# A change to a kernel

A Trainium2 kernel in Tile. Each change is traced through the code before it is run; then its result is given, and at the end why.

## The inputs

From the reference program:

~~~python
D_MODEL = 1024
BATCH = 1
SEQ = 512
DEPTH = 1
D_MIX = D_MODEL
D_GROUP = D_MIX // 4
HEAD_DIM = 64
N_HEADS = D_GROUP // HEAD_DIM
Q_BLOCK = 128
RWKV_LORA = 32
CONV_WIDTH = 4
LRU_C = 8.0
RMS_EPS = 1e-6
GN_EPS = 64e-5
N_RWKV_SHIFT = 3 * D_GROUP + 2 * RWKV_LORA
N_IN = 14 * D_GROUP + N_HEADS + 2 * RWKV_LORA
DEPTH_2 = 2
GRID_W = 64
CTX_LEN = 256
N_MIXERS = 4
GROUP_W = D_MODEL // N_MIXERS
MIX_W = N_MIXERS * GROUP_W
N_FOURIER = GROUP_W // HEAD_DIM
N_DIFF = GROUP_W // HEAD_DIM
DIFF_QK = HEAD_DIM // 2
DIFF_V = HEAD_DIM
N_NA = GROUP_W // HEAD_DIM
NA_KH_MAX = 8
NA_KW = 16
N_GMLP = GROUP_W // HEAD_DIM
CHUNK = 128
D_FF = 2816
CONV_W = 3
ROPE_BASE = 10000.0
EPS = 1e-6
IN_W = GROUP_W + 3 * GROUP_W + 3 * GROUP_W + 2 * GROUP_W
_drawn_inputs = setup_inputs
def setup_inputs(seed=0):
    out = dict(first_inputs(seed))
    for name, value in second_inputs(seed + 1).items():
        if name != "x":
            out[name + "_2"] = value
    return out
def setup_inputs(seed=0):
    import zlib
    import numpy as np
    out = dict(_drawn_inputs(seed))
    spreads = {}
    factors = {'rwkv_w2': 8.0,
     'rwkv_a0': 4.527,
     'rwkv_a2': 4.866,
     'rwkv_k_k': 4.205,
     'rwkv_k_a': 3.335,
     'rwkv_ln_g': 4.309,
     'rwkv_ln_b': 8.0,
     'lru_b_a': 8.0,
     'lru_b_x': 8.0,
     'g_mix_2': 8.0,
     'g_ffn_2': 6.663,
     'diff_qn_2': 8.0,
     'diff_kn_2': 8.0,
     'diff_lam_2': 8.0,
     'diff_subln_2': 64.0,
     'na_qn_2': 8.0,
     'na_kn_2': 8.0,
     'na_rpb_2': 64.0,
     'gmlp_norm_2': 8.0,
     'gmlp_b_2': 8.0,
     'ffn_conv_b_2': 7.089}
    for name, (base, spread) in spreads.items():
        noise = np.random.default_rng([zlib.crc32(name.encode()), seed]).standard_normal(out[name].shape)
        drawn = base * np.exp(spread * noise) if base else spread * noise
        out[name] = jnp.asarray(drawn.astype(out[name].dtype))
    for name, factor in factors.items():
        out[name] = (out[name] * factor).astype(out[name].dtype)
    return out
~~~

## The kernel

This version passes the check below. Parts that the changes do not touch are left out, as marked.

~~~python
import math
from contextlib import ExitStack, contextmanager
import numpy as np
import concourse.bass as bass
import concourse.tile as tile
from concourse import mybir
F32 = mybir.dt.float32
F32R = mybir.dt.float32r
BF16 = mybir.dt.bfloat16
AF = mybir.ActivationFunctionType
ALU = mybir.AluOpType
AX = mybir.AxisListType
P = 128
D = 1024
KT = 8
N = 512
NC_ = 256
G = 256
H = 4
DFF = 2816
NFF = 22
FF_CHUNKS = ((0, 6), (6, 6), (12, 5), (17, 5))
NEG = -1e30
KW0 = math.exp(-0.5)
RMS_EPS = 1e-6
GN_EPS = 64e-5
WIN0 = (0, 8, 24, 32)
W_BUFS = dict(wr=3, wh=2, wl=2)
N_BUFS = 5
K_A, K_B = 2, 3
B_ORDER = "rw sq st fq fo lr ad ga"
M_ORDER = ("d0 a0 n0 e1 d1 na a1 gm fo", "d0 a0 n0 e1 d1 na a1 gm fo")
B_LANES = dict(rw=18, at=5, qkv=9, wa=4)
M_LANES = dict(d=6, na=4)
M_BANKS = dict(dz=3, da="dz", nz=2, nf="nz", dt=1, nt="dt", ft="dt")
C1 = dict(norm_g=8, mu=7, w0=2, a0=2, k_k=2, k_a=2, r_k=2, ln_g=2, ln_b=2,
          conv0=2, conv1=2, conv2=2, conv3=2, conv_b=2, b_a=2, b_x=2, lam=2,
          final_g=8, b_forget=1)
C2 = dict(b_ada=48, g_mix=8, g_ffn=8, fc0=44, fc1=44, fc2=44, fcb=44, subln=1, nqn=1, nkn=1, gn=2)
R2 = dict(dqn=32, dkn=32, dlam=128)
def _offsets(spec):
    off, o = {}, 0
    for k, n in spec.items():
        off[k] = (o, n)
        o += n
    return off, o
C1_OFF, C1_N = _offsets(C1)
C2_OFF, C2_N = _offsets(C2)
R2_OFF, R2_N = _offsets(R2)
class Stream:
    def __init__(self, name, n, xd, idx, off):
        self.name, self.n, self.nt, self.idx, self.off = name, n, n // P, idx, off
        self.xd = xd
        self.x = self.y = self.r1 = None
class Kern:
    def __init__(self, ctx, tc, a, out, taps=None):
        self.ctx, self.tc, self.nc, self.a, self.out = ctx, tc, tc.nc, a, out
        self.taps = taps or {}
        self.uid = 0
        pool = lambda name, **k: ctx.enter_context(tc.tile_pool(name=name, bufs=1, **k))
        self.cp = pool("const")
        self.xp = pool("xp")
        self.hp = pool("hp")
        self.wp = pool("wp")
        self.sm = pool("sm")
        self.np = pool("np")
        self.psm = pool("psm", space=bass.MemoryType.PSUM)
        self.dp = pool("dp", space=bass.MemoryType.DRAM)
        self.lane = "n"
        self.weng, self.late = None, False
        self.ntag = "mm"
    def nm(self, s="t"):
        self.uid += 1
        return f"{s}{self.uid}"
    @contextmanager
    def phase(self, name, banks, lanes):
        with self.tc.tile_pool(name="ps_" + name, bufs=1, space=bass.MemoryType.PSUM, reuse_waits="tile") as psp, \
                self.tc.tile_pool(name="wk_" + name, bufs=1, reuse_waits="tile") as work:
            self.psp, self.work, self.banks, self.lanes = psp, work, banks, lanes
            yield
    def ps(self, shape, tag):
        if tag == "ff":
            self.uid += 1
            tag = "mm" if self.uid % 4 == 0 else tag
        if isinstance(self.banks.get(tag), str):
            tag = self.banks[tag]
        if tag == "mm":
            return self.psm.tile(shape, F32, name=self.nm("ps"), tag="mm", bufs=2)
        return self.psp.tile(shape, F32, name=self.nm("ps"), tag=tag, bufs=self.banks[tag])
    def t2(self, n=512):
        if self.lane == "n":
            t = self.np.tile([P, 512], F32, name=self.nm("t2"), tag="t2", bufs=N_BUFS)
        else:
            t = self.work.tile([P, 512], F32, name=self.nm("t2"), tag="t2" + self.lane, bufs=self.lanes[self.lane])
        return t if n == 512 else t[:, :n]
    def small(self, shape, dt=F32, tag=None, bufs=8):
        return self.sm.tile(shape, dt, name=self.nm("sm"), tag=tag or "sm" + self.lane, bufs=bufs)
    def dma(self, out, in_):
        if out.dtype == F32R:
            out = out.bitcast(F32)
        if in_.dtype == F32R:
            in_ = in_.bitcast(F32)
        self.nc.sync.dma_start(out, in_)
    def tap(self, name, src):
        if name in self.taps:
            self.nc.sync.dma_start(self.taps[name], src)
    def copy(self, out, in_):
        self.nc.any.tensor_copy(out, in_)
    def split(self, hi, lo, src, eng=None):
        self.nc.scalar.copy(hi, src)
        (eng or self.nc.vector).tensor_tensor(lo, src, hi.bitcast(F32), ALU.subtract)
    def weights(self, dram, nk):
        w, parts = nk * P, []
        for q in range(2):
            raw, hi, lo = (self.wtile(t, F32 if t == "wr" else F32R)[:, :w] for t in ("wr", "wh", "wl"))
            self.dma(raw, dram[:, q * w : (q + 1) * w])
            self.split(hi, lo, raw, self.weng)
            parts.append((hi, lo))
        return parts
    def wtile(self, tag, dt=F32):
        return self.wp.tile([P, 1024], dt, name=self.nm(tag), tag=tag, bufs=W_BUFS[tag])
# ... lines 122 to 141 left out
    def proj_b(self, dram, groups, tag="mm", at=None):
        nc = self.nc
        parts = self.weights(dram, KT)
        def step(bank, lhs, b, i, k, start, stop):
            fh, fl = lhs[2 * b + i]
            hi, lo = parts[k // 4]
            wh, wl = (t[:, (k % 4) * 256 : (k % 4 + 1) * 256] for t in (hi, lo))
            nc.tensor.matmul(bank[:, i], fh(k), wh, start=start, stop=False)
            nc.tensor.matmul(bank[:, i], fh(k), wl, start=False, stop=False)
            nc.tensor.matmul(bank[:, i], fl(k), wh, start=False, stop=stop)
        for q, (lhs, evac) in enumerate(groups):
            lhs = lhs() if callable(lhs) else lhs
            nb = len(lhs) // 2
            if at is not None:
                banks = [self.ps([P, 2, 256], tag) for _ in range(nb)]
                for k in range(KT):
                    if q == 0 and k in at:
                        at[k]()
                    for b in range(nb):
                        for i in range(2):
                            step(banks[b], lhs, b, i, k, k == 0 and i == 0, k == KT - 1 and i == 1)
                for b in range(nb):
                    evac(b, banks[b])
                continue
            for b in range(nb):
                bank = self.ps([P, 2, 256], tag)
                for i in range(2):
                    for k in range(KT):
                        step(bank, lhs, b, i, k, k == 0, k == KT - 1)
                evac(b, bank)
    def rsqrt(self, v, new):
        nc = self.nc
        y, t = new(), new()
        nc.scalar.activation(t, v, AF.Ln)
        nc.scalar.activation(y, t, AF.Exp, scale=-0.5)
        nc.vector.tensor_tensor(t, y, y, ALU.mult)
        nc.vector.scalar_tensor_tensor(t, v, -0.5, t, ALU.mult, ALU.mult)
        nc.vector.scalar_tensor_tensor(y, t, 1.5, y, ALU.add, ALU.mult)
        return y
    def rstd_small(self, ss, scale, eps, post=1.0):
        m = ss.shape[1]
        new = lambda: self.small([P, 16])[:, :m]
        v = new()
        self.nc.vector.tensor_scalar(v, ss, scale, eps, ALU.mult, ALU.add)
        y = self.rsqrt(v, new)
        if post != 1.0:
            self.nc.vector.tensor_scalar_mul(y, y, post)
        return y
    def consts(self):
        nc, cp, a = self.nc, self.cp, self.a
        ld = lambda key, shape, src=None: self._ld(cp, key, shape, src)
        self.ident = ld("ident", [P, P])
        self.c1 = ld("cols1", [P, C1_N])
        self.ones = cp.tile([P, P], F32, name="ones")
        nc.vector.memset(self.ones, 1.0)
        self.zero = cp.tile([P, 1], F32, name="zero")
        nc.vector.memset(self.zero, 0.0)
        self.hsum = ld("hsum", [P, P])
        self.caus = cp.tile([P, 2, P], BF16, name="caus")
        self.identb = cp.tile([P, P], BF16, name="identb")
        nc.vector.tensor_copy(self.identb, self.ident)
        self.identr = cp.tile([P, P], F32R, name="identr")
        nc.vector.tensor_copy(self.identr, self.ident)
    def consts2(self):
        cp = self.cp
        self.cs64 = self._ld(cp, "cs64", [P, 256])
    def _ld(self, pool, key, shape, src=None, name=None):
        t = pool.tile(shape, F32, name=name or key)
        self.dma(t, self.a[key] if src is None else src)
        return t
    def col1(self, key, j=0):
        o, n = C1_OFF[key]
        return self.c1[:, o + j : o + j + 1]
    def add_sq(self, s, k, key="ss", scale=1.0):
        sq = self.t2(s.n)
        self.nc.scalar.activation(sq, s.x[:, k, :], AF.Square, scale=scale)
        if k == 0:
            setattr(s, key, sq)
        else:
            acc = getattr(s, key)
            self.nc.vector.tensor_tensor(acc, acc, sq, ALU.add)
    def mean_sq(self, s, sums):
        nc = self.nc
        ss = self.ps([P, 4], self.ntag)[:, : s.nt]
        for t in range(s.nt):
            nc.tensor.matmul(ss[:, t : t + 1], sums[:, t * P : (t + 1) * P], self.ones[:, 0:1], start=True, stop=True)
        v = self.small([P, 4])[:, : s.nt]
        nc.vector.tensor_scalar(v, ss, 1.0 / D, RMS_EPS, ALU.mult, ALU.add)
        return v
    def spread(self, s, r):
        tp = self.ps([P, s.n], self.ntag)
        for t in range(s.nt):
            self.nc.tensor.matmul(tp[:, t * P : (t + 1) * P], r[:, t : t + 1].to_broadcast([P, P]), self.ident,
                                  start=True, stop=True)
        out = self.t2(s.n)
        self.copy(out, tp)
        return out
    def rstd(self, s):
        self.rstd_a(s)
        self.rstd_b(s)
    def rstd_a(self, s):
        s.rt = self.rsqrt(self.mean_sq(s, s.ss), lambda: self.small([P, 4])[:, : s.nt])
    def rstd_b(self, s):
        s.r = self.spread(s, s.rt)
    def norm_split(self, s, gcol, hH, hL, mcol=None):
        nc = self.nc
        for k in range(KT):
            t = self.t2(s.n)
            nc.vector.scalar_tensor_tensor(t, s.x[:, k, :], gcol(k), s.r, ALU.mult, ALU.mult)
            if mcol is None:
                self.split(hH[:, k, :], hL[:, k, :], t)
            else:
                nc.scalar.activation(hH[:, k, :], t, AF.Identity, bias=mcol(k))
                nc.vector.scalar_tensor_tensor(hL[:, k, :], t, mcol(k), hH[:, k, :].bitcast(F32),
                                               ALU.add, ALU.subtract)
    def xy(self, s):
        pool = self.xp if s.n == N else self.cxp
        return pool.tile([P, KT, s.n], F32, name=self.nm("xy"), tag="xy" + s.name, bufs=1)
    def load_x(self, s):
        s.x = self.xy(s)
        for k in range(0, KT, 2):
            self.dma(s.x[:, k : k + 2], s.xd[:, k : k + 2])
        for k in range(KT):
            self.add_sq(s, k)
    def store_x(self, s):
        s.xd = self.dp.tile([P, KT, s.n], F32, name=self.nm("xd"), tag="xd" + s.name, bufs=2)
        for k in range(0, KT, 2):
            self.dma(s.xd[:, k : k + 2], s.x[:, k : k + 2])
    def res(self, s, d):
        t = self.t2(s.n)
        self.dma(t, s.xd[:, d])
        return t
    def h_tiles(self, n, s="x"):
        pool = self.hp if n == N else self.cxp
        hH = pool.tile([P, KT, n], F32R, name=self.nm("hH"), tag="hH" + s, bufs=1)
        hL = pool.tile([P, KT, n], F32R, name=self.nm("hL"), tag="hL" + s, bufs=1)
        return hH, hL
    def transpose(self, out, in_):
        k = in_.partition_size() if hasattr(in_, "partition_size") else in_.shape[0]
        self.nc.tensor.transpose(out, in_, self.ident[:k, :k])
    def first_block(self, s, con, filler):
# ... lines 283 to 304 left out
        self.cxp = self.ctx.enter_context(self.tc.tile_pool(name="cxp", bufs=1))
# ... lines 306 to 312 left out
        def con_norm():
            self.rstd_b(con)
            self.modulated(con, 0, 0)
        for c, step in enumerate((lambda: self.load_x(con), lambda: self.rstd_a(con), con_norm, None)):
            def ev(j, q, acc, c=c):
                d = 2 * c + j
                nc.vector.tensor_tensor(x[:, d, :], self.res(s, d), acc, ALU.add)
                self.add_sq(s, d)
                self.add_sq(s, d, "sg", self.col1("final_g", d))
# ... lines 322 to 342 left out
    def final_norm(self, s):
        s.r1 = self.spread(s, s.r1)
        for k in range(KT):
            self.nc.vector.scalar_tensor_tensor(s.x[:, k, :], s.x[:, k, :], self.col1("final_g", k), s.r1,
                                                ALU.mult, ALU.mult)
        self.store_x(s)
    def gates(self, which):
        for row, c in which:
            def ev(j, s, acc, row=row):
                g = self.t2()
                self.nc.scalar.activation(g, acc, AF.Silu)
                y = self.y[:, row + j, :]
                self.nc.vector.tensor_tensor(y, y, g, ALU.mult)
            self.proj_a(self.a["win1"][c], [self.hx], ev)
    def qkv(self, cq, ck, cv):
        nc, a = self.nc, self.a
        self.lane = "qkv"
        qt, kt, v = ([self.t2() for _ in range(2)] for _ in range(3))
        self.proj_a(a["win1"][cq], [self.hx],
                    lambda j, s, acc: nc.scalar.activation(qt[j], acc, AF.Copy, scale=0.125))
        self.proj_a(a["win1"][ck], [self.hx], lambda j, s, acc: self.copy(kt[j], acc))
        self.proj_b(a["win1"][cv], [(self.lhs_x, lambda b, bank: self.copy(
            v[b].rearrange("p (i d) -> p i d", i=2), bank))])
        rows = lambda t, h: t[h // 2][h % 2 * 64 : h % 2 * 64 + 64]
        return (lambda h: rows(qt, h)), (lambda h: rows(kt, h)), lambda i: v[i // 2][:, (i % 2) * 256 : (i % 2) * 256 + 256]
    def flip(self, p, nk, tag):
        tp = self.ps([P, 512], tag)
        for kt in range(nk):
            self.transpose(tp[:, kt * P : (kt + 1) * P], p[:, kt * P : (kt + 1) * P])
        pt = self.t2()
        self.copy(pt[:, : nk * P], tp[:, : nk * P])
        return pt
    def pv_pair(self, pts, vals, g, out, grid=None, tag="at"):
        acc = self.ps([P, P], tag)
        for kt, v in enumerate(vals):
            for i in range(2):
                h = 2 * g + i
                self.nc.tensor.matmul(acc[64 * i : 64 * i + 64, :], v[:, h * 64 : h * 64 + 64],
                                      pts[i][:, kt * P : (kt + 1) * P], start=(kt == 0), stop=(kt == len(vals) - 1))
        self.copy(out, acc if grid is None else grid(acc))
    def fox(self, qkv):
        nc = self.nc
        qp, kt, v = qkv
        self.lane = "at"
        for qt in range(4):
            nk = (qt + 1) * P
            pts = []
            for h in range(H):
# ... lines 391 to 396 left out
                m, sums = self.small([P, 1]), self.small([P, 1])
                nc.vector.tensor_reduce(m, z[:, :nk], AX.X, ALU.max, negate=True)
                p = self.t2(nk)
                nc.scalar.activation(p, z[:, :nk], AF.Exp, bias=m, accum_out=sums)
                nc.vector.reciprocal(sums, sums)
                nc.vector.tensor_scalar(p, p, sums, None, ALU.mult)
                pts.append(self.flip(p, qt + 1, "at"))
# ... lines 404 to 406 left out
    def stick(self, qkv):
# ... lines 408 to 410 left out
        for qt in range(4):
            nk = (qt + 1) * P
            pts = []
            for h in range(H):
# ... lines 415 to 419 left out
                keep = self.t2(nk)
                nc.scalar.activation(keep, z[:, :nk], AF.Sigmoid, scale=-1.0)
                nc.scalar.activation(beta, z[:, :nk], AF.Sigmoid)
                nc.vector.tensor_tensor_scan(keep[:, ::-1], keep[:, ::-1],
# ... lines 424 to 429 left out
    def rwkv(self):
# ... lines 431 to 437 left out
        masks = work.tile([P, 704], BF16, name="masks")
# ... lines 439 to 448 left out
        def shift(acc, i):
            t = self.t2()
            nc.scalar.activation(t, acc, AF.Copy, scale=omu[:, i : i + 1])
            nc.vector.scalar_tensor_tensor(t[:, 1:N], acc[:, 0 : N - 1], self.col1("mu", i), t[:, 1:N],
                                           ALU.mult, ALU.add)
            return t
        low = {}
        def ev_low(j, s, acc):
# ... lines 457 to 459 left out
            else:
# ... lines 461 to 470 left out
                self.cumr = self.work.tile([P, 512], F32R, name="cumr")
# ... lines 472 to 477 left out
        fs = {}
        for key, c, i0 in (("r", 8, 0), ("k", 9, 2), ("v", 10, 4)):
            def ev(j, s, acc, key=key, i0=i0):
                fs[key, j] = shift(acc, i0 + j)
# ... lines 482 to 484 left out
    def rwkv_pair(self, hp, r, k, v, low, lora, gmask, lmask):
# ... lines 486 to 489 left out
        big = lambda tag, dt=F32, bufs=1: work.tile([P, 8, P], dt, name=self.nm(tag), tag=tag, bufs=bufs)
        kk = self.t2()
        nc.scalar.activation(kk, k, AF.Copy, scale=col("k_k"))
# ... lines 493 to 518 left out
        nc.scalar.activation(fac, fac, AF.Exp, scale=-KW0)
# ... lines 520 to 523 left out
        nc.scalar.activation(ea, sg, AF.Exp, scale=-KW0)
        er = self.t2()
        nc.scalar.activation(er, cs, AF.Exp, scale=-KW0)
        eb = cs
        nc.scalar.activation(eb, cs, AF.Exp, scale=KW0)
# ... lines 529 to 538 left out
        ar = work.tile([P, 4, 2, P], F32, name=self.nm("ar"), tag="ar", bufs=1)
# ... lines 540 to 555 left out
        gb = work.tile([P, 8, 2, P], F32, name=self.nm("gb"), tag="gb", bufs=1)
# ... lines 557 to 559 left out
        for h in range(2):
            c = slice(h * 64, h * 64 + 64)
            ga = t4(self.t2())
            for src in (be, ka):
                for b in range(0, 4, 2):
# ... lines 565 to 568 left out
                    u = slice(4 * h + b, 4 * h + b + 2)
                    if src is be:
                        nc.vector.tensor_tensor(gb[:, u], g, gm(2), ALU.mult)
                    else:
# ... lines 573 to 579 left out
        cu = work.tile([P, 8, 64], F32, name=self.nm("cu"), tag="cu", bufs=1)
        cl = work.tile([P, 8, 64], F32, name=self.nm("cl"), tag="cl", bufs=1)
# ... lines 582 to 587 left out
        def prod(lhs, rhs):
            out = self.ps([P, 4, 64], "rw")
            for b in range(4):
                for q in halves:
                    nc.tensor.matmul(out[q, b], lhs[q, b], rhs(q, b), start=True, stop=True)
            return out
        gd = [work.tile([P, 4, 64], F32, name=self.nm("gd"), tag="gd", bufs=2) for _ in range(2)]
# ... lines 595 to 614 left out
        for h, us in enumerate(hs):
# ... lines 616 to 623 left out
            for b in range(4):
                nc.tensor.matmul(px[lo, b], xx[hi, b], cu[hi, 4 * h + b], start=True, stop=True)
            nc.scalar.activation(up[lo, us, hi], px[lo], AF.Copy, scale=-1.0)
        up0 = self.ps([P, 4, 2, 64], "rw")
        for h in range(2):
            for b in range(4):
                nc.tensor.matmul(up0[:, b, h], up[:, 4 * h + b], z[:, b, h], start=True, stop=True)
        u0 = self.t2().rearrange("p (b h i) -> p b h i", b=4, h=2)
        nc.scalar.activation(u0, up0, AF.Copy, scale=-1.0)
        atp = self.ps([P, 4, P], "rw")
        for h in range(2):
# ... lines 635 to 637 left out
        at = self.t2().rearrange("p (b t) -> p b t", b=4)
        nc.scalar.activation(at, atp, AF.Copy, scale=-1.0)
        yt = self.t2()
        y4 = yt.rearrange("p (b h i) -> p b h i", b=4, h=2)
        st = None
        for b in range(4):
            if st is None:
                u = u0[:, 0]
            else:
                upz = self.ps([P, 2, 64], "rw")
                nc.tensor.matmul(upz, at[:, b, :], st, start=True, stop=True)
                u = work.tile([P, 2, 64], F32, name=self.nm("u"), tag="u", bufs=2)
                nc.vector.tensor_tensor(u, u0[:, b], upz, ALU.add)
            if b < 3:
# ... lines 652 to 655 left out
                sn = work.tile([P, P], F32, name=self.nm("sn"), tag="sn", bufs=3)
                if st is None:
                    nc.vector.scalar_tensor_tensor(sn, sp, fac[:, b : b + 1], self.hsum, ALU.mult, ALU.mult)
                else:
# ... lines 660 to 662 left out
            for h in range(2):
                un = 4 * h + b
                nc.tensor.matmul(yp[:, h], gk[:, un], tk("v", h, b), start=(h == 0), stop=False)
                nc.tensor.matmul(yp[:, h], gb[:, un, 1, :], u[:, h], start=False, stop=(h == 1 and st is None))
            if st is not None:
                nc.tensor.matmul(yp.rearrange("p h i -> p (h i)"), ar[:, b, 1, :], st, start=False, stop=True)
            nc.scalar.copy(y4[:, b], yp)
# ... lines 670 to 676 left out
        sq = self.t2()
        nc.scalar.activation(sq, yt, AF.Square)
        var = self.small([P, 8])
        nc.vector.reduce_sum(var, sq.rearrange("p (g i) -> p g i", i=64), AX.X)
# ... lines 681 to 685 left out
        yo = self.t2()
        nc.scalar.activation(yo, tp, AF.Identity, bias=col("ln_b"), scale=col("ln_g"))
        nc.vector.tensor_tensor(self.y[:, 4 + hp, :], yo, bon, ALU.add)
    def lru(self):
# ... lines 690 to 693 left out
        def ev(j, s, acc):
            col = lambda key: self.col1(key, j)
            xc = self.t2()
            nc.scalar.activation(xc, acc, AF.Identity, bias=col("conv_b"), scale=col("conv3"))
            for w in range(3):
                d = 3 - w
# ... lines 700 to 713 left out
            nc.scalar.activation(s1, s1, AF.Ln)
            nc.vector.tensor_scalar(s2, col("lam"), -1.0, 0.0, ALU.mult, ALU.max)
            nc.vector.tensor_tensor(s2, s1, s2, ALU.subtract)
            nc.vector.tensor_scalar_mul(s2, s2, 8.0)
            av = self.t2()
            th = self.t2()
            nc.scalar.activation(av, rr, AF.Exp, scale=s2)
            nc.scalar.activation(th, rr, AF.Tanh, scale=s2)
            a2 = rr
            nc.scalar.activation(a2, av, AF.Square)
            nc.vector.scalar_tensor_tensor(a2, a2, 1.0, th, ALU.add, ALU.mult)
            nc.scalar.activation(a2, a2, AF.Sqrt, scale=-1.0)
            nc.vector.tensor_tensor(ii, ii, xc, ALU.mult)
            nc.vector.tensor_tensor(ii, ii, a2, ALU.mult)
            nc.vector.tensor_tensor_scan(self.y[:, 6 + j, :], av, ii, 0.0, ALU.mult, ALU.add)
        self.proj_a(a["win1"][13], [self.hx], ev)
    def col2(self, key, j=0):
        o, n = C2_OFF[key]
        return self.c2[:, o + j : o + j + 1]
    def row2(self, key):
        o, n = R2_OFF[key]
        return self.r2[:, o : o + n]
    def layer_consts(self, li):
        a, cp = self.a, self.lp
        self.c2 = cp.tile([P, C2_N], F32, name=self.nm("c2"), tag="c2", bufs=2)
        self.dma(self.c2, a["cols2"][li])
    def layer_rows(self, li):
        self.r2 = self.lp.tile([P, R2_N], F32, name=self.nm("r2"), tag="r2", bufs=1)
        self.dma(self.r2, self.a["rows2"][li])
    def ada(self, li):
        nc, a = self.nc, self.a
        self.lane = "n"
        if li == 0:
            self.sc = self.cp.tile([P, KT, 32], F32, name="sc")
# ... lines 748 to 751 left out
        mod = self.lp.tile([P, 48, 2], F32, name=self.nm("mod"), tag="mod", bufs=2)
        for g in range(12):
            acc = self.ps([P, P], "ad")
            for k in range(KT):
                w = self.work.tile([P, 512], F32, name=self.nm("wa"), tag="wa", bufs=self.lanes["wa"])
# ... lines 757 to 760 left out
            row = self.work.tile([P, P], F32, name=self.nm("row"), tag="row", bufs=1)
# ... lines 762 to 769 left out
    def ada_rows(self, li):
        nc, a = self.nc, self.a
        mod = self.lp.tile([P, 48, 2], F32, name=self.nm("mod"), tag="mod", bufs=2)
        nc.gpsimd.memset(mod, 0.0)
        v = self.work.tile([P, 2, D], F32, name="cr")
        self.dma(v, a["ccr"])
        nc.scalar.activation(v, v, AF.Silu)
        for t in range(48):
            w = self.work.tile([P, D], F32, name=self.nm("wr"), tag="adw", bufs=2)
            self.dma(w, a["wadaT"][t])
            for i in range(2 if t < 16 else 1):
                out = self.work.tile([P, D], F32, name=self.nm("ado"), tag="ado", bufs=1)
# ... lines 782 to 786 left out
    def gain_mod(self, mod):
        nc = self.nc
        g = self.lp.tile([P, 2, KT, 2], F32, name=self.nm("gmod"), tag="gmod", bufs=2)
        for q, (key, m) in enumerate((("g_mix", 1), ("g_ffn", 4))):
            o = C2_OFF[key][0]
            nc.vector.scalar_tensor_tensor(
                g[:, q], mod[:, m * 8 : m * 8 + 8, :], 1.0,
                self.c2[:, o : o + 8].rearrange("p (c o) -> p c o", o=1).to_broadcast([P, 8, 2]),
                ALU.add, ALU.mult)
        return g
    def mcol(self, m, k, s):
        return self.mod[:, m * 8 + k, s.idx : s.idx + 1]
    def modulated(self, s, q, m):
        s.hH, s.hL = self.h_tiles(s.n, s.name)
        g = self.gmod[:, q, :, s.idx]
        if s.r1 is not None:
            g = self.lp.tile([P, KT], F32, name=self.nm("gf"), tag="gf", bufs=1)
            o, n = C1_OFF["final_g"]
            self.nc.vector.tensor_tensor(g, self.gmod[:, q, :, s.idx], self.c1[:, o : o + n], ALU.mult)
        self.norm_split(s, lambda k: g[:, k : k + 1], s.hH, s.hL, lambda k: self.mcol(m, k, s))
# ... lines 807 to 818 left out
                def side(*steps):
                    def run():
                        lane, self.lane, self.ntag = self.lane, "n", "nz"
                        for st in steps:
                            st()
                        self.lane, self.ntag = lane, "mm"
                    return run
# ... lines 826 to 829 left out
                def nb_():
                    s = con if last else lat
                    self.rstd_b(s)
                    self.modulated(s, 0, 0)
                def bufs():
                    if li == 0:
                        self.final_norm(lat)
                        lat.r1 = None
                    for s in (lat, con):
                        s.y = self.xy(s)
                at = ({K_A: side(na_)}, {K_B: side(nb_)})
                v = {}
                def d0():
                    v["d0"] = self.diff_first(li, d, [lat, con] if last else [con, lat], at, side(bufs))
                def n0():
                    v["n0"] = self.na_proj(li, lat, con, not last)
                def a0():
                    self.diff_attend(d, 0, *v["d0"])
                def na():
                    self.na(li, *v["n0"])
                def e1():
                    v["e1"] = self.diff_second(li, d)
                def d1():
                    v["d1"] = v["e1"]()
                def a1():
                    self.diff_attend(d, 1, *v["d1"])
                def gm():
                    self.gmlp(li, streams)
                def fo():
                    self.fourier(li, streams)
# ... lines 860 to 876 left out
    def layer(self, li):
        self.c2, self.mod, self.gmod = self.mods[li]
    def joint(self, tag, bufs, dt=F32, w=N + NC_, pool=None):
        return (pool or self.mp).tile([P, w], dt, name=self.nm(tag), tag=tag, bufs=bufs)
    def rhs(self, s):
        return (lambda k: s.hH[:, k, :], lambda k: s.hL[:, k, :], s.n)
    def lhs(self, s):
        return [((lambda k, i=i: s.hH[:, k, i * P : (i + 1) * P]),
                 (lambda k, i=i: s.hL[:, k, i * P : (i + 1) * P])) for i in range(s.nt)]
# ... lines 886 to 897 left out
            def ev(j, i, acc, c=c, s=streams[q]):
                d = 2 * c + j
                nc.vector.scalar_tensor_tensor(s.x[:, d, :], acc, self.mcol(2, d, s), self.res(s, d),
                                               ALU.mult, ALU.add)
                self.add_sq(s, d)
# ... lines 903 to 917 left out
            for j in range(2):
                pf = [self.t2().rearrange("p (i d) -> p i d", i=2) for _ in range(s.nt // 2)]
                for t in range(s.nt // 2):
                    pp = self.ps([P, 2, 256], "ft")
                    for i in range(2):
                        nc.tensor.matmul(pp[:, i], s.y[:, j, (2 * t + i) * P : (2 * t + i + 1) * P], self.cs64,
                                         start=True, stop=True)
                    self.copy(pf[t], pp)
                c = self.ps([P, m + 1], "mm")
                sn = self.ps([P, m - 1], "mm")
                for tt in range(s.nt):
                    nc.tensor.matmul(c, pf[tt // 2][:, tt % 2, 0:P], part(tt, 0, m + 1),
                                     start=(tt == 0), stop=(tt == s.nt - 1))
                for tt in range(s.nt):
                    nc.tensor.matmul(sn, pf[tt // 2][:, tt % 2, P:256], part(tt, 2 * m + 2, m - 1),
                                     start=(tt == 0), stop=(tt == s.nt - 1))
                sb = self.t2(m)[:, 1:]
                nc.scalar.copy(sb, sn)
                y = s.y[:, j, :]
                nc.vector.tensor_tensor(y[:, 1:m], c[:, 1:m], sb, ALU.subtract)
                nc.vector.tensor_tensor(y[:, m + 1 : s.n][:, ::-1], c[:, 1:m], sb, ALU.add)
                nc.scalar.copy(y[:, 0 : m + 1 : m], c[:, 0 : m + 1 : m])
    def gmlp(self, li, streams):
        nc, a = self.nc, self.a
        self.lane = "n"
        self.proj_a(a["win2a"][li, 1], [self.rhs(s) for s in streams],
                    lambda j, q, acc: self.copy(streams[q].y[:, 6 + j, :], acc))
        ws = self.mp.tile([P, 512], F32, name=self.nm("gws"), tag="gws", bufs=1)
        self.dma(ws, a["gws"][li])
        bs = self.mp.tile([P, 256], F32, name=self.nm("gbs"), tag="gbs", bufs=1)
        self.dma(bs, a["gbs"][li])
        fs = []
        def evv(s):
            def ev(b, bank):
                f = self.t2()
                self.copy(f.rearrange("p (i d) -> p i d", i=2), bank)
                fs.append((s, b, f))
            return ev
        self.proj_b(a["win2b"][li, 6], [(self.lhs(s), evv(s)) for s in streams])
        for t in [f for _, _, f in fs[::-1]] + [s.y[:, 6:8, :] for s in streams]:
            nc.scalar.activation(t, t, AF.Gelu_apprx_tanh)
        for s, b, f in fs:
            self.head_scale(f, f, self.head_rstd(f, 8, 1.0 / 64, RMS_EPS), 8)
            v = f.rearrange("p (i d) -> p i d", i=2)
            acc = self.ps([P, 2, 2, P], "mm")
            for j in range(2):
                for i in range(2):
                    for g in (2 * j, 2 * j + 1):
                        o = (g % 2) * 64
                        nc.tensor.matmul(acc[o : o + 64, j, i], v[:, i, g * 64 : g * 64 + 64],
                                         ws[:, g * P : (g + 1) * P], start=True, stop=True)
            t = self.t2().rearrange("p (j i q) -> p j i q", j=2, i=2)
            for j in range(2):
                nc.vector.scalar_tensor_tensor(t[:, j], acc[:, j], self.col2("gn", j),
                                               bs[:, j * P : (j + 1) * P].rearrange("p (o q) -> p o q", o=1)
                                               .to_broadcast([P, 2, P]), ALU.mult, ALU.add)
            y = s.y[:, 6:8, b * 256 : (b + 1) * 256]
            nc.vector.tensor_tensor(y, y, t.rearrange("p j i q -> p j (i q)"), ALU.mult)
    def head_rstd(self, src, nh, scale, eps, post=1.0):
        nc = self.nc
        sq = self.t2(src.shape[1])
        nc.scalar.activation(sq, src, AF.Square)
        ss = self.small([P, 16])[:, :nh]
        nc.vector.reduce_sum(ss, sq.rearrange("p (h d) -> p h d", h=nh), AX.X)
        return self.rstd_small(ss, scale, eps, post)
    def head_scale(self, out, src, r, nh):
        w = src.shape[1] // nh
        self.nc.vector.tensor_tensor(out.rearrange("p (h d) -> p h d", h=nh), src.rearrange("p (h d) -> p h d", h=nh),
                                     r.rearrange("p (h o) -> p h o", o=1).to_broadcast([P, nh, w]), ALU.mult)
    def diff_setup(self, li, lat, con, ctx_out):
        nc = self.nc
        self.lane = "d"
        dp = self.work
        lam_init = 0.8 - 0.6 * math.exp(-0.3 * li)
        dl = self.row2("dlam").rearrange("p (a b d) -> p a b d", a=2, b=2)
        pr = self.small([P, 2, 32], tag="dl", bufs=1)
        nc.vector.tensor_tensor(pr, dl[:, :, 0, :], dl[:, :, 1, :], ALU.mult)
        es = self.small([P, 2], tag="dl2", bufs=1)
        nc.vector.reduce_sum(es, pr, AX.X)
        nc.scalar.activation(es, es, AF.Exp)
        lam = self.small([P, 1], tag="lam", bufs=2)
        nc.vector.tensor_tensor(lam, es[:, 0:1], es[:, 1:2], ALU.subtract)
        nc.vector.tensor_scalar(lam, lam, lam_init, None, ALU.add)
        gains = self.small([P, 2, 32], tag="dg", bufs=1)
        nc.vector.tensor_scalar_mul(gains[:, 0], self.row2("dqn"), 32 ** -0.5)
        nc.vector.tensor_copy(gains[:, 1], self.row2("dkn"))
        cs = dp.tile([P, 4, 2, 32], F32, name=self.nm("rcs"), tag="rcs", bufs=1)
        sn = dp.tile([P, 4, 2, 32], F32, name=self.nm("rsn"), tag="rsn", bufs=1)
        bc = lambda x, w: x.rearrange("p (o d) -> p o d", o=1).to_broadcast([P, 4, w])
        for q in range(2):
            self.dma(cs[:, :, q], self.a["rope"][:, 0])
            self.dma(sn[:, :, q], self.a["rope"][:, 1])
            nc.vector.tensor_tensor(cs[:, :, q], cs[:, :, q], bc(gains[:, q], 32), ALU.mult)
            for e in range(2):
                half = sn[:, :, q, e * 16 : e * 16 + 16]
                nc.vector.tensor_tensor(half, half, bc(gains[:, q, (1 - e) * 16 : (1 - e) * 16 + 16], 16), ALU.mult)
        qs = [lat] + ([con] if ctx_out else [])
        va = dp.tile([P, 6, 256], F32, name=self.nm("va"), tag="va", bufs=1)
# ... lines 1016 to 1020 left out
    def diff_heads(self, d, s, b, bank, out=None):
# ... lines 1022 to 1026 left out
        self.head_scale(t, f, r, 16)
        o = self.t2() if out is None or s is d["lat"] else out
        h4 = lambda x: x.rearrange("p (a h d) -> p a h d", a=4, h=4)
        bc = lambda x, w: x.rearrange("p t a (o d) -> p (t a) o d", o=1).to_broadcast([P, 4, 4, w])
        if s is d["lat"]:
            tt = slice(2 * b, 2 * b + 2)
            nc.gpsimd.tensor_tensor(h4(o), h4(t), bc(cs[:, tt], 32), ALU.mult)
# ... lines 1034 to 1038 left out
            eih = lambda x, dims: x.rearrange("p (" + dims + " d) -> p e i d", e=2, i=2)
            dst = t if out is None else out
            nc.vector.tensor_tensor(eih(dst, "e i"), eih(o, "i e"), eih(t2, "i e"), ALU.add)
            return dst
# ... lines 1043 to 1047 left out
    def diff_stack(self, d, s, b, o, ks, qst):
        nc = self.nc
        w = slice(s.off + b * 256, s.off + b * 256 + 256)
        for e, (dst, hs) in enumerate(((qst, slice(0, 2)), (ks, slice(0, 3, 2)))):
# ... lines 1052 to 1054 left out
            st = self.work.tile([P, 8, 3, 32], F32R, name=self.nm("hl"), tag="hl", bufs=2)
# ... lines 1056 to 1065 left out
    def diff_operands(self):
        ks, qst = (self.work.tile([P, 4, N + NC_], F32R, name=self.nm(t), tag=t, bufs=1) for t in ("ks", "qst"))
        self.nc.gpsimd.memset(ks[96:99].bitcast(F32), 1.0)
        return ks, qst
# ... lines 1070 to 1074 left out
            def evqk(b, bank, s=s):
                self.diff_stack(d, s, b, self.diff_heads(d, s, b, bank), ks, qst)
            def evv(b, bank, s=s):
                t = s.off // P + 2 * b
                self.copy(va[:, t : t + 2], bank)
# ... lines 1080 to 1084 left out
    def diff_second(self, li, d):
        self.lane = "d"
        slot = lambda s, b: s.y[:, b, :] if s is d["lat"] else s.y[:, 0:2, :].rearrange("p a t -> p (a t)")
        self.proj_b(self.a["win2b"][li, 1], [(self.lhs(s), lambda b, bank, s=s: self.diff_heads(
            d, s, b, bank, slot(s, b))) for s in (d["lat"], d["con"])])
        def stack():
            ks, qst = self.diff_operands()
            for s in (d["lat"], d["con"]):
                for b in range(s.nt // 2):
                    self.diff_stack(d, s, b, slot(s, b), ks, qst)
            return ks, qst
        return stack
    def diff_attend(self, d, g, ks, qst):
# ... lines 1098 to 1102 left out
        for s in qs:
# ... lines 1104 to 1106 left out
            for kt in tiles:
                att = []
                for i in range(2):
                    pts = []
                    for c in range(2):
# ... lines 1112 to 1114 left out
                        pt = self.t2(s.n)
                        nc.scalar.activation(pt, z, AF.Exp)
                        pts.append(pt)
                    nc.vector.scalar_tensor_tensor(pts[0], pts[1], d["nlam"], pts[0], ALU.mult, ALU.add)
# ... lines 1119 to 1123 left out
            sq = self.t2(s.n)
            nc.scalar.activation(sq, acc, AF.Square)
            ss = self.ps([P, s.n], "dz")
            nc.tensor.matmul(ss, self.hsum, sq, start=True, stop=True)
# ... lines 1128 to 1130 left out
    def diff_stats(self, d, ks, qst):
# ... lines 1132 to 1139 left out
        def stat(z, col, e):
            nc.scalar.activation(z, z, AF.Exp, bias=mx[:, col, e : e + 1], accum_out=sm[:, col, e : e + 1])
        for s in qs:
            for c0 in range(s.off // P, s.off // P + s.nt, 2):
                lt = [qst[0:96, (c0 + i) * P : (c0 + i + 1) * P] for i in range(2)]
                z2 = self.ps([P, 2, 256], "dz")
                for i in range(2):
                    nc.tensor.matmul(z2[:, i], lt[i], ks[0:96, N : N + NC_], start=True, stop=True)
                nc.vector.tensor_reduce(mx[:, c0 : c0 + 2, 0], z2, AX.X, ALU.max, negate=True)
                for i in range(2):
                    stat(z2[:, i], c0 + i, 0)
                if s is lat:
                    for i in range(2):
                        z1 = self.ps([P, N], "dz")
                        nc.tensor.matmul(z1, lt[i], ks[0:96, 0:N], start=True, stop=True)
                        nc.vector.tensor_reduce(mx[:, c0 + i, 1:2], z1, AX.X, ALU.max, negate=True)
                        stat(z1, c0 + i, 1)
        new = lambda *dims: self.small([P, *dims])
# ... lines 1158 to 1160 left out
        nc.vector.tensor_tensor(f, bc, mx[:, :nm], ALU.subtract)
        nc.scalar.activation(f, f, AF.Exp)
        nc.vector.tensor_tensor(f, f, sm[:, :nm], ALU.mult)
        nc.vector.tensor_tensor(t, f[:, :, 0], f[:, :, 1], ALU.add)
# ... lines 1165 to 1177 left out
    def na_proj(self, li, lat, con, ctx_out):
# ... lines 1179 to 1191 left out
        def evqk(s, key):
            def ev(b, bank):
# ... lines 1194 to 1200 left out
                for g in range(2):
                    dst, src = (qp if key == "nqn" else kt)[s.name][g], tp[:, g]
                    if s is lat:
                        dst = dst.rearrange("p (c r) -> p c r", r=8)[:, :, 4 * b : 4 * b + 4]
                        src = src.rearrange("p (r c) -> p c r", c=64)
# ... lines 1206 to 1211 left out
        vc = self.mp.tile([P, 2, 256], F32, name=self.nm("nvc"), tag="nvc", bufs=1)
        vd = self.dp.tile([N, 256], F32, name=self.nm("vd"), tag="vd", bufs=1)
        vdr = vd.rearrange("(c t r) d -> r c t d", t=4, r=2)
        def evv(b, bank):
            t = self.t2().rearrange("p (i d) -> p i d", i=2)
            self.copy(t, bank)
            for rr in range(2):
                self.dma(vdr[rr][:, 2 * b : 2 * b + 2], t[rr * 64 : rr * 64 + 64])
# ... lines 1220 to 1222 left out
    def na(self, li, qs, qp, kt, vctx, vd):
        nc, a = self.nc, self.a
        self.lane = "na"
        for s in qs:
            lat = s.n == N
            for b in range(s.nt):
                if lat:
                    w = WIN0[b]
                    vw = self.mp.tile([P, 2, 256], F32, name=self.nm("nvw"), tag="nvw", bufs=2)
# ... lines 1232 to 1236 left out
                for h in range(H):
# ... lines 1238 to 1240 left out
                    if lat:
                        mm, sm = self.small([P, 2]), self.small([P, 2])
                        m = self.small([P, 1])
                        bias = self.mp.tile([P, 256], F32, name=self.nm("nb"), tag="nb", bufs=2)
# ... lines 1245 to 1249 left out
                        nc.vector.tensor_tensor_reduce(p[:, 0:256], z[:, 0:256], bias, 1.0, NEG,
                                                       ALU.add, ALU.max, mm[:, 0:1])
                        nc.vector.reduce_max(mm[:, 1:2], z[:, 256:512], AX.X)
                        nc.vector.tensor_reduce(m, mm, AX.X, ALU.max, negate=True)
                        nc.scalar.activation(p[:, 0:256], p[:, 0:256], AF.Exp, bias=m, accum_out=sm[:, 0:1])
                        nc.scalar.activation(p[:, 256:512], z[:, 256:512], AF.Exp, bias=m, accum_out=sm[:, 1:2])
                        rs = self.small([P, 1])
                        nc.vector.tensor_tensor(rs, sm[:, 0:1], sm[:, 1:2], ALU.add)
                    else:
                        m, rs = self.small([P, 1]), self.small([P, 1])
                        z = self.ps([P, 256], "nz")
                        nc.tensor.matmul(z, q, kt["c"][g][c, :], start=True, stop=True)
                        nc.vector.tensor_reduce(m, z, AX.X, ALU.max, negate=True)
                        p = self.t2(256)
                        nc.scalar.activation(p, z, AF.Exp, bias=m, accum_out=rs)
                    nc.vector.reciprocal(rs, rs)
                    nc.vector.tensor_scalar(p, p, rs, None, ALU.mult)
                    pts.append(self.flip(p, len(vals), "nf"))
# ... lines 1268 to 1275 left out
    def ffn(self, li, streams):
        nc, lat = self.nc, streams[0]
        last = len(FF_CHUNKS) - 1
        U = {}
        def norm(q, m, nli):
            def b():
                self.rstd_b(lat)
                self.layer(nli)
                self.modulated(lat, q, m)
                self.layer(li)
            return [lambda: self.rstd_a(lat), b]
# ... lines 1287 to 1313 left out
    def ffn_up(self, li, ci, streams, U, steps=()):
        nc = self.nc
        f0, nf = FF_CHUNKS[ci]
        for f in range(f0, f0 + nf):
            z = {}
            def ev(j, q, acc, f=f):
# ... lines 1320 to 1322 left out
                zz = self.work.tile([P, n], F32, name=self.nm("z"), tag=f"z{j}" + s.name, bufs=2)
                nc.scalar.activation(zz, acc, AF.Identity, bias=self.col2("fcb", t), scale=self.col2("fc1", t))
                nc.vector.scalar_tensor_tensor(zz[:, 1:], acc[:, : n - 1], self.col2("fc0", t), zz[:, 1:],
                                               ALU.mult, ALU.add)
# ... lines 1327 to 1333 left out
                uH = self.work.tile([P, n], F32R, name=self.nm("uH"), tag="uH" + s.name, bufs=8)
                uL = self.work.tile([P, n], F32R, name=self.nm("uL"), tag="uL" + s.name, bufs=8)
# ... lines 1336 to 1346 left out
            def ev(j, q, acc, c=c):
                d, s = 2 * c + j, streams[q]
                nc.vector.scalar_tensor_tensor(s.x[:, d, :], acc, self.mcol(5, d, s), s.x[:, d, :],
                                               ALU.mult, ALU.add)
                if norm:
                    self.add_sq(s, d)
            self.proj_a(self.a[f"dn2_{ci}"][li, c], rh, ev, nk=nf, tag="ff")
def _cols(v):
    v = np.asarray(v, np.float32).reshape(-1)
    return v.reshape(-1, P).T
def _chunks_b(w):
    k, m = w.shape
    return np.ascontiguousarray(
        w.reshape(k // P, P, m // 256, 256).transpose(2, 1, 0, 3).reshape(m // 256, P, (k // P) * 256))
def _chunks_a(w):
    k, m = w.shape
    return np.ascontiguousarray(
        w.reshape(k // P, P, m // 256, 2, P).transpose(2, 1, 3, 0, 4).reshape(m // 256, P, (k // P) * 256))
def _xt(x):
    n = x.shape[0]
    return np.ascontiguousarray(x.T.reshape(KT, P, n).transpose(1, 0, 2))
def _win1(w):
    z = lambda n: np.zeros((D, n), w.dtype)
    c = lambda o, n=G: w[:, o : o + n]
    rw = 2052
    parts = [c(0), c(256), c(512), c(768), c(1028), c(1284), c(1540), c(1796),
             c(rw), c(rw + 256), c(rw + 512),
             np.concatenate([c(rw + 768, 64), z(64), c(1024, 4), z(124)], axis=1),
             c(2884), c(3140), c(3396)]
    return np.stack([(_chunks_b if q in (2, 6) else _chunks_a)(t)[0] for q, t in enumerate(parts)])
def _cols1(i):
    pad = lambda v, n: np.concatenate([np.asarray(v, np.float32).reshape(-1), np.zeros(n - np.size(v), np.float32)])
    cw = i["lru_conv_w"][0]
    src = dict(norm_g=i["norm_g"], mu=pad(i["rwkv_mu"], 896), w0=i["rwkv_w0"], a0=i["rwkv_a0"], k_k=i["rwkv_k_k"],
               k_a=i["rwkv_k_a"], r_k=i["rwkv_r_k"], ln_g=i["rwkv_ln_g"], ln_b=i["rwkv_ln_b"],
               conv0=cw[0], conv1=cw[1], conv2=cw[2], conv3=cw[3], conv_b=i["lru_conv_b"], b_a=i["lru_b_a"],
               b_x=i["lru_b_x"], lam=i["lru_lambda"], final_g=i["final_g"], b_forget=pad(i["b_forget"], 128))
    return np.ascontiguousarray(np.concatenate([_cols(src[k]) for k in C1], axis=1))
def _lora(w2, a2):
    out = np.zeros((P, 2 * G), np.float32)
    out[0:32, :G] = w2
    out[32:64, G:] = a2
    return out
def _lruw(wa, wx):
    out = np.zeros((P, 4, P), np.float32)
    for q, w in enumerate((wa, wx)):
        for j in range(2):
            for i in range(2):
                out[i * 64 : i * 64 + 64, 2 * q + j, i * 64 : i * 64 + 64] = w[2 * j + i]
    return out.reshape(P, 4 * P)
# ... lines 1397 to 1418 left out
def _arrays1(i):
    a = {}
    a["xT"] = _xt(i["x"][0])
    a["win1"] = _win1(i["w_in"][0])
    a["wout1"] = _chunks_a(i["w_out"][0])
    a["cols1"] = _cols1(i)
    a["lora"] = _lora(i["rwkv_w2"][0], i["rwkv_a2"][0])
    a["lruw"] = _lruw(i["lru_w_a"][0], i["lru_w_x"][0])
    return a
def _cols2(i, li):
    fc = i["ffn_conv_2"][li]
    src = dict(b_ada=i["b_ada_2"][li], g_mix=i["g_mix_2"][li], g_ffn=i["g_ffn_2"][li], fc0=fc[0], fc1=fc[1],
               fc2=fc[2], fcb=i["ffn_conv_b_2"][li], subln=np.tile(np.asarray(i["diff_subln_2"][li]), 2),
               nqn=np.tile(np.asarray(i["na_qn_2"][li]), 2), nkn=np.tile(np.asarray(i["na_kn_2"][li]), 2),
               gn=np.asarray(i["gmlp_norm_2"][li]).reshape(-1))
    return np.concatenate([_cols(src[k]) for k in C2], axis=1)
def _rows2(i, li):
    src = dict(dqn=i["diff_qn_2"][li], dkn=i["diff_kn_2"][li], dlam=i["diff_lam_2"][li])
    row = np.concatenate([np.asarray(src[k]).reshape(-1) for k in R2])
    return np.broadcast_to(row, (P, row.size))
# ... lines 1439 to 1502 left out
def _prepare(i):
    a = {}
    for part in (_arrays1(i), _arrays2(i), _const(), _const2()):
        a.update(part)
    return {k: np.ascontiguousarray(v, dtype=np.float32) for k, v in a.items()}
# ... lines 1508 to 1534 left out
def _body(tc, a, out, taps=None):
    with ExitStack() as ctx:
        kern = Kern(ctx, tc, a, out, taps)
        kern.lp = ctx.enter_context(tc.tile_pool(name="lp", bufs=1))
# ... lines 1539 to 1542 left out
        def filler():
            kern.layer_consts(0)
            kern.mods = [kern.ada(0)]
        kern.first_block(lat, con, filler)
        kern.second_block(lat, con)
def kernel(**inputs):
# ... lines 1549 to 1553 left out
    args = {k: nc.dram_tensor(f"in_{k}", v.shape, mybir.dt.from_np(v.dtype), kind="ExternalInput").ap()
            for k, v in arrays.items()}
    out = nc.dram_tensor("out_0", (P, KT, N), F32, kind="ExternalOutput").ap()
# ... lines 1557 to 1563 left out
~~~

## The check

Each version is built for the chip and then run in the instruction-level simulator with its race detector on. The run must end, and the outputs must be finite and agree with the reference within bounds. A version can fail by a data race, a semaphore race, a deadlock, NaN or inf, wrong values, a read of memory that it has not written, or a refusal by the build. The simulator fills memory that was never written with NaN and refuses most reads of bytes that still belong to an earlier tile. Tile gives a tile its slot at its first write; tiles of one tag take their slots in the order in which the code first writes them, while other ready work may be reordered; a deadlock over slots is found when the kernel is built. The race detector takes semaphore waits and drains, with what follows from them, as order. Queue order serves between TensorE's matmuls and transposes, except in the row-tile case below; on another engine it does not order a compute instruction's write after an earlier compute instruction's read, whatever the distance. It also counts as data races, when nothing orders them, two engines on one PSUM bank and 32-partition quadrant, reads included; two matmuls from different row tiles of one tiling mode into one bank and quadrant; and two Pool instructions in which different Q7 cores both read or both write the same 16 partitions, the cores being counted from each operand's start partition. A wait on an engine's compute instruction covers its earlier compute instructions. Most reads of SBUF or PSUM bytes last written under another tensor's name are refused, padding included.

## Change 1, to the kernel above

~~~diff
--- before.py
+++ after.py
@@ -27,6 +27,7 @@
 WIN0 = (0, 8, 24, 32)
 W_BUFS = dict(wr=3, wh=2, wl=2)
 N_BUFS = 5
+G_ENG = lambda nc: nc.vector
 K_A, K_B = 2, 3
 B_ORDER = "rw sq st fq fo lr ad ga"
 M_ORDER = ("d0 a0 n0 e1 d1 na a1 gm fo", "d0 a0 n0 e1 d1 na a1 gm fo")
@@ -954,9 +955,14 @@
                 fs.append((s, b, f))
             return ev
         self.proj_b(a["win2b"][li, 6], [(self.lhs(s), evv(s)) for s in streams])
-        for t in [f for _, _, f in fs[::-1]] + [s.y[:, 6:8, :] for s in streams]:
-            nc.scalar.activation(t, t, AF.Gelu_apprx_tanh)
+        for s in streams:
+            if s is streams[0]:
+                for j in range(2):
+                    self.gelu(s.y[:, 6 + j, :])
+            else:
+                self.gelu(s.y[:, 6:8, :].rearrange("p j t -> p (j t)"))
         for s, b, f in fs:
+            self.gelu(f)
             self.head_scale(f, f, self.head_rstd(f, 8, 1.0 / 64, RMS_EPS), 8)
             v = f.rearrange("p (i d) -> p i d", i=2)
             acc = self.ps([P, 2, 2, P], "mm")
@@ -973,6 +979,16 @@
                                                .to_broadcast([P, 2, P]), ALU.mult, ALU.add)
             y = s.y[:, 6:8, b * 256 : (b + 1) * 256]
             nc.vector.tensor_tensor(y, y, t.rearrange("p j i q -> p j (i q)"), ALU.mult)
+    def gelu(self, x):
+        nc = self.nc
+        t = self.t2(x.shape[1])
+        c = 2.0 * math.sqrt(2.0 / math.pi)
+        nc.scalar.activation(t, x, AF.Square)
+        G_ENG(nc).scalar_tensor_tensor(t, t, 1.0 / 0.044715, x, ALU.add, ALU.mult)
+        nc.scalar.activation(t, t, AF.Exp, scale=-0.044715 * c)
+        nc.vector.tensor_scalar(t, t, 1.0, None, ALU.add)
+        nc.vector.reciprocal(t, t)
+        nc.vector.tensor_tensor(x, x, t, ALU.mult)
     def head_rstd(self, src, nh, scale, eps, post=1.0):
         nc = self.nc
         sq = self.t2(src.shape[1])
~~~

### Trace

1. The diff, hunk by hunk.
   - `G_ENG = lambda nc: nc.vector` is a module constant that names VectorE. It allocates nothing.
   - In `gmlp`, the loop of `AF.Gelu_apprx_tanh` over every `f` and every `s.y[:, 6:8, :]` is removed. Calls to `self.gelu` replace it: two [P,512] halves for `streams[0]`, one flattened [P,512] view for the other stream, and `self.gelu(f)` at the head of each trip of the `fs` loop.
   - The new method `gelu` takes one `t2` tile of the current lane. It runs Square and Exp on ScalarE, and `scalar_tensor_tensor`, `tensor_scalar`, `reciprocal` and `tensor_tensor` on VectorE. No PSUM tag and no hand-written semaphore changes.

2. Shapes and operands.
   - `gmlp` sets `self.lane = "n"`, so `self.t2(x.shape[1])` comes from `self.np`, tag `t2`, `bufs=N_BUFS`, which is 5.
   - For the latent stream `s.y[:, 6 + j, :]` is [P,512], with j = 0 and 1.
   - For the context stream, n = 256. `s.y[:, 6:8, :]` is two adjacent rows of 256 in a [P, 8, 256] tile, so `"p j t -> p (j t)"` is a contiguous [P,512].
   - `f` is [P,512].
   - `t2(512)` returns the whole tile, so every pair of operands matches in shape, and all are F32 in SBUF from partition 0. Both VectorE two-input operations start in quadrant 0, so the Trainium skill's differing-quadrant hang does not arise.

3. Who writes the bytes first?
   - `s.y[:, 6 + j, :]` is written by the `self.copy` in the first `proj_a`, for j = 0 and 1.
   - `f` is written whole by `evv` through the rearranged view.
   - `t` is written whole by Square before any read.
   - In the loop, `self.gelu(f)` precedes `head_scale(f, f, ...)`, `head_rstd` and the matmuls that read `v`.
   - The y halves are activated before `nc.vector.tensor_tensor(y, y, t..., ALU.mult)`. No read of stale or unwritten bytes appears.

4. Could slots of `t2` deadlock?
   - With both streams, `fs` holds three tiles: b = 0 and 1 of the latent, b = 0 of the context. Two of five slots remain.
   - First writes in order: f0, f1, f2, g0, g1, g2, then per trip the gelu t, `sq`, and the affine t.
   - g0 and g1 take the two free slots. g2 needs g0 or g1 back; g0 ends at `tensor_tensor(x, x, t, ALU.mult)`, which depends on nothing later.
   - Trip 0: gelu t ends at f0's update, `sq` ends at `reduce_sum`, and the affine t ends at the y multiply.
   - The middle trip, f1, finds f0's slot free as well, after trip 0's matmuls. The last trip, f2, finds more.
   - Would a strict rotation hand g2 the slot of f0? `spread` keeps `s.r` in this tag while `norm_split` writes eight further tiles through five slots, so slots come from those that are free. No cycle is visible. With one stream only two `f` are held.

5. Ordering between engines.
   - Each call alternates: Square (ScalarE), `G_ENG(nc).scalar_tensor_tensor` (VectorE), Exp (ScalarE), then three VectorE operations.
   - Every hand-over is a dependency on a named tile, which Tile turns into a semaphore wait. Same-engine pairs, such as `tensor_scalar` into `reciprocal`, are also tracked through `t`.
   - No row or slice is aliased under another name; the flattened view belongs to the same `s.y` tile. The removed activations carried no explicit waits. No race is found.

6. Algebra.
   - With c = 2·sqrt(2/π) = 1.5958, `t = x²`, then `(t + 22.364)·x = x³ + 22.364x`.
   - The Exp scale is −0.044715·c = −0.07136, giving exp(−c(x + 0.044715x³)).
   - Then x/(1 + e) is x·sigmoid(2·sqrt(2/π)(x + 0.044715x³)), the tanh form of gelu. At x = 1: exponent −1.667, e = 0.189, result 0.841, as expected. The sign, constant and argument order are right.

7. Range of the Exp.
   - Does anything bound it? No maximum is subtracted and no clamp stands between `scalar_tensor_tensor` and `AF.Exp`.
   - fp32 overflows past exponent 88.72, so x + 0.044715x³ must stay above −55.6.
   - At x = −10: −54.7, exponent 87.3, e about 9e37, still finite. At x = −10.5: −62.3, exponent 99.4, which is +inf. The limit is near x = −10.08.
   - The removed Gelu took any x without an intermediate of this size.

8. How large is x?
   - `modulated` scales the normalised x by `gmod`, which is (1 + mod)·g_mix, and the inputs multiply `g_mix_2` by 8. `first_inputs`, `second_inputs` and the draw of `win2a`/`win2b` are not printed.
   - If the gain is drawn near 1 and the weights keep unit variance, the pre-activations have a deviation near 8. About one element in ten then falls below −10, among 512·512 latent values. Even a deviation of 4 puts hundreds there.
   - This amplitude is likely rather than proven.

9. What follows from +inf?
   - inf + 1 is inf, its reciprocal is 0, and x·0 is −0, the correct limit. The final y would be finite and right.
   - Thus F does not follow. The only damage is the infinity in `t` itself, on the way. The Trainium skill does not say whether VectorE's iterative reciprocal returns 0 for inf.
   - For large positive x, Exp gives 0 and the result is x.

10. Remaining places.
    - `_place_table_sets` is left out. Exp and Square are already used by the kernel; how its placement treats the new order is not shown.
    - `self.small` is untouched, and SBUF does not grow. PSUM use is as before.

11. Weighing.
    - Slots, shapes, writers, order and algebra all close. The one open place is the unclamped `AF.Exp` on `scale=-0.044715 * c`, with inputs that carry an eightfold `g_mix_2`.
    - An infinity there is probable on every schedule. It counts as a failure if it is caught on the way, although it vanishes in the reciprocal.
    - The forecast is E by a narrow margin over a pass.

Verdict before the run: it produces NaN or inf (chance of passing: 47 in 100).

### Result

The version produced NaN or inf.

~~~text
NonfiniteError: dt.float32@t21620_7699_set:[[512, 128], [1, 512]]_acted has 7586 nonfinite elements, 11.5753173828125%
~~~

## Trying a fix

Step 7 found this fault. The message's [[512, 128], [1, 512]] tile fits `gelu`'s `t`; `_acted` points at the unclamped `AF.Exp` output. Its 7586 nonfinite elements, 11.575% of 65536, agree with step 8's one in ten. A repair must bound the Exp's input.

~~~diff
--- before.py
+++ after.py
@@ -986,4 +986,5 @@
         nc.scalar.activation(t, x, AF.Square)
         G_ENG(nc).scalar_tensor_tensor(t, t, 1.0 / 0.044715, x, ALU.add, ALU.mult)
+        nc.vector.tensor_scalar(t, t, -1000.0, None, ALU.max)
         nc.scalar.activation(t, t, AF.Exp, scale=-0.044715 * c)
         nc.vector.tensor_scalar(t, t, 1.0, None, ALU.add)
~~~

With `t` at least -1000, the exponent is at most 71.4 and Exp at most about 1e31, so the sum and its reciprocal stay finite and normal. Clamped elements have x below about -9.3 and come out near -1e-30, in place of a limit of 0. The clamp works in place on VectorE and takes no tile, so slots are unchanged. What remains is a second fault behind the first, such as values or the left-out table placement. Chance of passing: 88 in 100.

The patched version passed the check.

The run confirms that bounding the Exp's input removes the nonfinite values and that outputs stay within bounds; the patched version was not run on a chip. The patch cures the fault. Every `gelu` call keeps the change's formula and gains one VectorE instruction. What it gives up is the exact form of the far negative tail: the result there is near -1e-30 in place of a value closer to 0, a negligible difference. The words "must bound" are too strict: bounding the input is one repair, and the version before the change, whose gelu writes no exponential into a tile, passes too.

## Why change 1 failed

The rule comes from the message: the check refuses a nonfinite value that an activation writes into a tile, even one that a later reciprocal would remove. Before the change, `AF.Gelu_apprx_tanh` protected these lines: they wrote no exponential into a tile. The message does not name which `gelu` call wrote the tile.

On a chip the infinity would become 0 through the reciprocal and then −0, the correct limit, if the reciprocal of infinity is 0. The Trainium skill gives +Inf for `Exp` of +Inf; no run printed here settles that reciprocal, so harm is unclear (not run).

The trace in hindsight. The forecast was right. Step 7 decided it.

Three numbers are off:
- Step 6, "−0.07136": 0.044715·c is 0.0713548, so the scale is −0.07135.
- Step 7, "e about 9e37": the exponent 87.31 gives 8.3e37.
- Step 7, "The limit is near x = −10.08": the equation gives −10.06.

Step 8, "Even a deviation of 4 puts hundreds there", is low: about 0.6% of 262144 is roughly 1,600.

Step 8's amplitude was an estimate without the input draws. The result shows that the values do reach that far, at a share in one tile close to its "one element in ten". It also settles that an infinity on the way counts. Step 9's doubt about the reciprocal of infinity stays open. Step 10 rested on the unprinted `_place_table_sets`; the patched version passed with the same activations in the same order.

To carry over. When a line writes `AF.Exp` of an input that nothing bounds, as when it replaces a built-in activation, compute the input at which the exponent passes 88.72 and compare it with the scaled inputs, even if a later reciprocal would turn the infinity into the right limit.
